# A change to a kernel

A Trainium2 kernel in raw Bass. Each change is traced through the code before it is run; then its result is given, and at the end why.

## The inputs

From the reference program:

~~~python
D_MODEL = 1024
BATCH = 1
SEQ = 1024
DEPTH = 1
DEC_BATCH = 8
DEC_SEQ = 1
PAST_LEN = 2048
PAGE_SIZE = 128
NSA_HEADS = 8
NSA_KV_HEADS = 2
NSA_GROUP = NSA_HEADS // NSA_KV_HEADS
HEAD_DIM = 64
ROPE_DIM = HEAD_DIM // 4
ROPE_THETA = 500000.0
CMP_BLOCK = 32
CMP_STRIDE = 16
SEL_BLOCK = 64
SEL_TOPN = 16
WINDOW = 512
Q_BLOCK = 128
FORCE_BONUS = 1000.0
N_NSA_ROWS = 4
DN_HEADS = 4
DN_HEAD_DIM = 128
DN_WIDTH = DN_HEADS * DN_HEAD_DIM
DN_CONV = 4
DN_CHUNK = 64
N_GROUPS = 4
EXPERTS_PER_GROUP = 8
N_EXPERTS = N_GROUPS * EXPERTS_PER_GROUP
TOP_K = 2
D_EXPERT = 512
MOE_BLOCK = 128
EPS = 1e-6
NSA_Q_COLS = NSA_HEADS * HEAD_DIM
NSA_KV_COLS = NSA_KV_HEADS * HEAD_DIM
SPLIT_SIZES = (NSA_Q_COLS,) + (NSA_KV_COLS,) * 6 + (NSA_HEADS * 3, 3 * DN_WIDTH, DN_HEADS, DN_HEADS, DN_WIDTH, D_MODEL, D_MODEL)
IN_COLS = sum(SPLIT_SIZES)
kernel_name = 'hybrid_nsa_gdn_hmoe_step'
~~~

The reference program's inputs, by name, type and shape:

~~~text
x_prompt: float32 [1, 1024, 1024]
x_sample: float32 [8, 1, 1024]
cache_nsa: float32 [1, 160, 128, 4, 2, 64]
page_table: int32 [8, 16]
state_win: float32 [1, 8, 512, 2, 2, 64]
state_dn_conv: float32 [1, 8, 3, 1536]
state_dn_S: float32 [1, 8, 4, 128, 128]
norm_mix: float32 [1, 1024]
w_in: float32 [1, 1024, 5408]
q_norm: float32 [1, 64]
k_norm: float32 [1, 3, 64]
cmp_pos: float32 [1, 2, 32, 64]
w_cmp: float32 [1, 2, 32, 64, 64]
dn_conv_w: float32 [1, 4, 1536]
dn_A_log: float32 [1, 4]
dn_dt_bias: float32 [1, 4]
dn_norm: float32 [1, 128]
w_proj_a: float32 [1, 512, 1024]
w_proj_b: float32 [1, 512, 1024]
w_out: float32 [1, 1024, 1024]
norm_ffn: float32 [1, 1024]
w_router_g: float32 [1, 1024, 4]
b_router_g: float32 [1, 4]
w_router_e: float32 [1, 1024, 32]
b_router_e: float32 [1, 32]
w_gate: float32 [1, 32, 1024, 512]
w_up: float32 [1, 32, 1024, 512]
w_down: float32 [1, 32, 512, 1024]
~~~

## The kernel

This version passes the check below. Parts that the changes do not touch are left out, as marked.

~~~python
from contextlib import ExitStack
import numpy as np
import concourse.bass as bass
from concourse import mybir
F32 = mybir.dt.float32
I32 = mybir.dt.int32
ALU = mybir.AluOpType
ACT = mybir.ActivationFunctionType
AX = mybir.AxisListType
P = 128
D = 1024
KD = D // P
TP = 1024
TS = 8
TT = TP + TS
NT = TP // P
PAST = 2048
PAGE = 128
NPAGE = PAST // PAGE
WIN = 512
NH, NKV, HD = 8, 2, 64
ROT = 8
DH, DD = 4, 128
DW = DH * DD
NE, NG, EPG = 32, 4, 8
FE = 512
EPS = 1e-6
BIG = 1e30
NCP = 63
NCS = 127
NSEL = 33
# ... lines 32 to 38 stand in the diff
def constants():
    cols, where, at = [], {}, 0
    def put(name, a):
        nonlocal at
        full = np.zeros((P, int(np.prod(a.shape[1:]))), np.float32)
        full[:a.shape[0]] = a.reshape(a.shape[0], -1)
        cols.append(full)
        where[name] = (at, full.shape[1])
        at += full.shape[1]
    i = np.arange(P)
    put("ident", np.eye(P))
    put("ones", np.ones((P, P)))
    put("tri", (i[:, None] <= i[None, :]) * 1.0)
    put("strictT", (i[:, None] < i[None, :]) * 1.0)
    put("upper", np.where(i[None, :] >= i[:, None], BIG, 0.0))
    put("lower", np.where(i[None, :] < i[:, None], -BIG, 0.0))
    for s in (1, 2, 4, 8, 16, 32, 64):
        m = (i[:, None] // (2 * s) == i[None, :] // (2 * s)) & (i[:, None] // s % 2 == 1) & (i[None, :] // s % 2 == 0)
        put(f"level{s}", m * 1.0)
    inv = (np.float32(500000.0) ** (-np.arange(ROT, dtype=np.float32) / np.float32(ROT))).astype(np.float32)
    def angles(pos):
        return (pos.astype(np.float32)[..., None] * inv).astype(np.float32)
    pos = np.concatenate([np.arange(TP).reshape(NT, P), np.full((1, P), PAST)]).T
    put("cos", np.cos(angles(pos)))
    put("sin", np.sin(angles(pos)))
    put("ccos", np.cos(angles(16 * i + 31)))
    put("csin", np.sin(angles(16 * i + 31)))
    put("causal", np.where(i[None, :] > i[:, None], -BIG, 0.0))
    put("edge", np.where(i[None, :] <= i[:, None], -BIG, 0.0))
    n = np.arange(64)
    put("cmpmask", np.where(16 * n[None, None, :] + 31 > np.arange(TP).reshape(NT, P).T[:, :, None], -BIG, 0.0))
    put("cmpvalid", (i[:, None] >= 31) * 1.0)
    n, s = np.arange(NCS), np.arange(NSEL)
    put("ovl", ((16 * n[:, None] <= 64 * s + 63) & (16 * n[:, None] + 31 >= 64 * s)) * 1.0)
    put("bonus", np.tile(np.where((s == 0) | (s == 32) | (s == 31), 1000.0, 0.0), (64, 1)))
    h = np.arange(64)
    put("group", (h[:, None] // 4 == h[None, :] // 4) * 1.0)
    put("seq", (h[:, None] // 8 == np.arange(8)[None, :]) * 1.0)
    put("mhalf", np.full((P, 16), -0.5))
    put("eid", np.tile(np.arange(NE, dtype=np.float32), (P, 1)))
    put("blk", np.tile(128.0 * np.arange(NT + 1), (P, 1)))
    put("blkid", np.tile(1.0 * np.arange(MAXBLK), (P, 1)))
    put("tokvalid", (i[:, None] < TS) * 1.0)
    tok = np.arange(9 * P).reshape(9, P).T
    put("tok", np.stack([tok - TT] * 2, 2))
    return np.concatenate(cols, axis=1).astype(np.float32), where
CONST, WHERE = constants()
class Layout:
    def __init__(self, nc):
        self.nc = nc
        self.n = 0
        self.signals = Signals(nc)
    def at(self, name, offset, shape, dt=F32):
        self.n += 1
        return self.nc.alloc_sbuf_tensor_at(f"{name}_{self.n}", shape, dt, offset=offset)
class Signals:
    def __init__(self, nc):
        self.nc, self.made = nc, []
    def named(self, prefix):
        def sem(name):
            self.made.append(self.nc.alloc_semaphore(prefix + name))
            return self.made[-1]
        return sem
    def renew(self):
        self.nc.clear_and_free_semaphores(self.made)
        self.nc.all_engine_barrier()
        self.made = []
class Region:
    def __init__(self, L, start, end):
        self.L, self.start, self.end = L, start, end
    def __call__(self, name, shape, dt=F32):
        size = int(np.prod(shape[1:])) * (2 if dt == mybir.dt.bfloat16 else 4)
        r = self.L.at(name, self.start, shape, dt)
        self.start += (size + 31) // 32 * 32
        assert self.start <= self.end, (name, self.start, self.end)
        return r
BASE = 16512
A_HT = BASE
A_CONST = A_HT + KD * TT * 4
A_OB = A_CONST + ((CONST.shape[1] * 4 + 31) // 32) * 32
A_R = A_OB + DH * TT * 4
A_RS = A_R + NT * RW * 4
# ... lines 121 to 198 left out
class Steps:
    def __init__(self, engine, semaphore):
        self.engine, self.semaphore, self.n = engine, semaphore, 0
    def __call__(self, ins):
        self.n += 1
        ins.then_inc(self.semaphore, 1)
        self.engine.wait_ge(self.semaphore, self.n)
def block_project(nc, L, PS, C, w_in, hT, R, Rs, dnT, state_conv, conv_w, A_log, dt_bias, q_norm, k_norm, state_win, ab_p, ab_s,
                  out_conv_p, out_conv_s, kv_p, kv_s, win_p, win_s):
    NC = 12
    NR = 4 + 3 * TS
    ctx = ExitStack()
    with ctx:
# ... lines 212 to 214 left out
        rows_loaded, rows_tp, tail_tp, tail_copied, conv_done, silu_done, sq_done, sum_done, sum_copied, root_done, bcast_done, unit_done = map(
            sem, ("rows_loaded", "rows_tp", "tail_tp", "tail_copied", "conv", "silu", "sq", "sum", "sum_copied", "root", "bcast", "unit"))
# ... lines 217 to 228 left out
        par, y, z = F("decay_par", [P, 8]), F("decay_y", [P, NT, 4]), F("decay_z", [P, NT, 4])
        taps = F("conv_taps", [P, NC, NR])
        sq = F("q_sq", [P, 2, 12, HD])
        tail = L.at("conv_tail", A_RS, [P, NC * P])[32:43, :]
# ... lines 233 to 235 left out
        units, first = [], []
        for c, (pieces, at) in enumerate(loads):
            width = sum(b - a for a, b in pieces)
            first.append(len(units))
            if at is not None:
# ... lines 241 to 250 left out
        ends = first[1:] + [len(units)]
# ... lines 252 to 258 left out
        for c in range(NC):
            j, x = c // 4, c % 4
            silu_at[first[DN + j + 1] + (3 * x + 2 if j < 2 else x + 1)] = c
        sum_at = {i + 2: c for i, c in silu_at.items() if c < 8}
        norms = [(c, j, t0, n) for c in range(8) for j, (t0, n) in enumerate(((0, 512), (512, 512), (TP, TS)))]
        norm_at = {first[Z] + 3 + k: range(4 * k, 4 * k + 4) for k in range(6)}
# ... lines 265 to 270 left out
        def _(sp):
# ... lines 272 to 297 left out
            sp.dma_start(out_conv_p, tail[0:3, :]).then_inc(stored, 16)
            sp.dma_start(out_conv_s[:, 2, :], tail[3:3 + TS, :]).then_inc(stored, 16)
            sp.wait_ge(stored, 16 * 8)
        @block.tensor
        def _(pe):
# ... lines 303 to 335 left out
            for i, (c, m_rows, n, m, t, _) in enumerate(units):
# ... lines 337 to 341 left out
                for k in range(KD):
                    if m is None:
# ... lines 344 to 350 left out
                if i - 1 in first[DN + 1:]:
                    last_rows(first.index(i - 1) - DN - 1)
# ... lines 353 to 384 left out
        def _(pool):
            for c, n, x in cases:
                pool.wait_ge(act_copied, first[2] + c + 1)
# ... lines 388 to 408 left out
        def _(dve):
# ... lines 410 to 459 left out
            def keep_rows(j):
                dve.wait_ge(tail_tp, j + 1)
                nc.vector.tensor_copy(tail[:, 512 * j:512 * j + 512], PS[7][0:3 + TS, :]).then_inc(tail_copied, 1)
# ... lines 463 to 880 left out
def block_gate_compress(nc, L, PS, C, dnT, Os, R, Rs, dn_norm, obT, gates_p, gates_s, qT, kT, cmp_pos, w_cmp, cpos, kv_cmp):
    ctx = ExitStack()
    with ctx:
        sem = L.signals.named("h_")
        gain_loaded, silu_done, zg_done, sq_done, ss_done, mean_done, r_done, y_done, y_tp_done, ob_copied, dve_step = map(
            sem, ("gain", "silu", "zg", "sq", "ss", "mean", "r", "y", "y_tp", "ob_copied", "dve_step"))
# ... lines 887 to 1023 left out
def load_pair_weights(nc, engine, w_cmp, W, loaded):
    for i in range(2):
        for t in range(2):
            for a in range(2):
                engine.dma_start(W[64 * t:64 * t + 64, i, :, a, :],
# ... lines 1029 to 1077 left out
def block_attend_prompt(nc, L, PS, C, qT, kT, kcT, kv_cmp, R, gates, oaT):
# ... lines 1079 to 1081 left out
    with ctx:
# ... lines 1083 to 1098 left out
        def pieces(i):
            segments = []
            for branch, first in ((1, 0), (2, window(i))):
                segments.append([[(branch, a, k, min(4, i + 1 - k), 0)] for a, k in enumerate(range(first, i + 1, 4))])
# ... lines 1103 to 1114 left out
        def quads(i):
            sel = [(1, g, SEL + k * P, P, k) for k in range(i + 1) for g in range(2)]
            rest = [(2, g, at(i, 2, k), P, k) for k in range(window(i), i + 1) for g in range(2)]
            rest += [(0, g, CMP, NCP, 0) for g in range(2)]
            a, b = ([x[n:n + 4] for n in range(0, len(x), 4)] for x in (sel, rest))
# ... lines 1120 to 1128 left out
        on_act = [n == 0 and q is not None for u, k, n, q in stream]
        real = [sum(1 for s in stream[:f] if s[3] is not None) for f in range(len(stream) + 1)]
# ... lines 1131 to 1138 left out
        def _(pe):
# ... lines 1140 to 1167 left out
            def turn(f):
# ... lines 1169 to 1173 left out
                if quad is None:
# ... lines 1175 to 1184 left out
            def weigh(f):
                if f < 0 or stream[f][3] is None:
# ... lines 1187 to 1192 left out
                for x, (branch, g, at, keys, kt) in enumerate(quad):
                    if branch == 0:
                        v, first, last = kv_cmp[0:NCP, 1, 64 * g:64 * g + 64], True, True
                    else:
                        c = (VS0, VW0)[branch - 1] + 64 * g
                        v, first, last = R[:, kt, c:c + 64], kt == (0, window(i))[branch - 1], kt == i
                    ins = nc.tensor.matmul(PS[6 + u % 2][64 * g:64 * g + 64, branch * P:(branch + 1) * P], v,
                                           PT[real[f] % RING][0:keys, x * P:(x + 1) * P], start=first, stop=last)
# ... lines 1201 to 1212 left out
        def copy_quad(engine, f):
            u, k, n, quad = stream[f]
            engine.wait_ge(tp_done, f + 1)
# ... lines 1216 to 1218 left out
            if quad is None:
                if u >= 2:
                    engine.wait_ge(fin_done, u - 1)
                put(Bt[u % 2], src[:, 0:3 * P]).then_inc(done, 1)
                return
            if real[f] >= RING:
                engine.wait_ge(pv_done, real[f] - RING + 1)
# ... lines 1226 to 1381 left out
def block_cache_keys(nc, L, PS, C, cache, pages, w_cmp, cpos, qbd, kcs, vcs):
    HP = NPAGE // 2
    ctx = ExitStack()
    with ctx:
# ... lines 1386 to 1400 left out
        def copies(engine, parity, done):
            def copy(b, n):
                half, q = n // 6, n % 6
                engine.wait_ge(tp_done, QS * b + n + 1)
# ... lines 1405 to 1407 left out
                if b >= 2:
                    engine.wait_ge(half_done if q < 4 else s_done, b - 1)
# ... lines 1410 to 1417 left out
            def halves(b):
                engine.wait_ge(half_done, b + 1)
                if b:
                    engine.wait_ge(kv_done, b)
# ... lines 1422 to 1426 left out
            def sums(b):
                engine.wait_ge(kv_done, b + 1)
# ... lines 1429 to 1443 left out
        def _(sp):
            for s, (b, half) in enumerate(steps):
                if s >= 3:
                    sp.wait_ge(tp_done, 6 * (s - 2))
                for p in range(HP):
                    page = sp.value_load(pages[0:1, NPAGE * b + HP * half + p:NPAGE * b + HP * half + p + 1], min_val=0, max_val=cache.shape[0] - 1)
# ... lines 1450 to 1507 left out
def block_attend_sample(nc, L, PS, C, cache, pages, state_win, kcsT, vcs, qbd, snew, g64, sw, Rs, oaT):
    ctx = ExitStack()
    with ctx:
# ... lines 1511 to 1530 left out
        def load_values(queue, first, end, loaded):
            for n in range(first, end):
                b, p = n // NPAGE, n % NPAGE
                v = v_lo[:, b] if b < 4 else v_hi[:, b - 4]
                page = queue.value_load(pages[0:1, n:n + 1], min_val=0, max_val=cache.shape[0] - 1)
# ... lines 1536 to 1720 left out
def block_out(nc, L, PS, C, x_p, x_s, w_out, norm_ffn, w_rg, w_re, b_rg, b_re, mixed, x1, h2_rows, logits, y_p, y_s):
    ctx = ExitStack()
    with ctx:
# ... lines 1724 to 1736 left out
        wr = Y("o_wr", [P, KD, NG + NE])
        bias = Y("o_bias", [P, NG + NE])
# ... lines 1739 to 1747 left out
        def _(sp):
            for t, n in tiles:
# ... lines 1750 to 1753 left out
                if t == 0:
# ... lines 1755 to 1757 left out
                    sp.dma_start(wr[:, :, NG:NG + NE], w_re.rearrange("(k p) n -> p k n", p=P)).then_inc(small_loaded, 16)
                    sp.dma_start(bias[:, 0:NG], b_rg.unsqueeze(0).to_broadcast([P, NG])).then_inc(small_loaded, 16)
                    sp.dma_start(bias[:, NG:NG + NE], b_re.unsqueeze(0).to_broadcast([P, NE])).then_inc(small_loaded, 16)
# ... lines 1761 to 1769 left out
        def _(pe):
# ... lines 1771 to 1779 left out
            for t, n in tiles:
# ... lines 1781 to 1793 left out
                for k in range(KD):
                    ins = nc.tensor.matmul(PS[6 + t % 2][0:n, 0:NG + NE], h2T[:, t % 2, k, 0:n], wr[:, k, :], start=(k == 0), stop=(k == KD - 1))
                ins.then_inc(lg_done, 1)
        @block.vector
        def _(dve):
# ... lines 1799 to 1801 left out
            def copy_logits(t, n):
                dve.wait_ge(lg_done, t + 1)
                nc.vector.tensor_tensor(logits[0:n, t, :], PS[6 + t % 2][0:n, 0:NG + NE], bias[0:n, :], ALU.add).then_inc(lg_copied, 1)
# ... lines 1805 to 1858 left out
def block_route(nc, L, PS, C, logits, weight, tokens, slot_weight, blocks, weights):
# ... lines 1860 to 1862 left out
    with ctx:
        sem = L.signals.named("t_")
        step_sem, exp_in, exp_done, a_ready, rank_done, iota_done, iota_ready, hot_ready, table_done = map(
            sem, ("step", "exp_in", "exp", "a_ready", "rank", "iota", "iota_ready", "hot_ready", "table"))
        load_gate_and_up, load_down = weights[5:]
        Y = Region(L, A_HT, A_CONST)
        g, e = logits[:, :, 0:NG], logits[:, :, NG:NG + NE]
# ... lines 1870 to 1872 left out
        le, tmp, tmp2 = N("le", NE), N("tmp", NE), N("tmp2", NE)
        oh = [N("oh1", NE), N("oh2", NE)]
        m1, m2, ei = N("m1", 1), N("m2", 1), N("ei", 1)
        A = N("A", NE)
        before = Y("t_before", [P, NT1 + 1, NE])
        ex, w1 = N("ex", 1), N("w1", 1)
        count, over, end, end2, shift, eid128 = (Y("t_" + s, [P, NE]) for s in ("count", "over", "end", "end2", "shift", "eid128"))
        cmpb = Y("t_cmp", [P, NE, NT])
        eb = Y("t_eb", [P, MAXOVER, NE])
        ebs = Y("t_ebs", [P, MAXOVER])
        slotf, pos, base = N("slotf", 2), N("pos", 2), N("base", 2)
        iota, blk128 = Y("t_iota", [P, P]), Y("t_blk128", [P, MAXBLK])
        Z = Region(L, A_W + 49152, A_OA)
        hot, eq, val = Z("t_hot", [P, 2 * NT1, P]), Z("t_eq", [P, 2 * NT1, MAXBLK]), Z("t_val", [P, 2 * NT1, 2, MAXBLK])
        far = Y("t_far", [P, MAXBLK])
# ... lines 1888 to 1890 left out
        def _(dve):
# ... lines 1892 to 1900 left out
            V.memset(tokens[:, MAXBLK:MAXBLK + 2, 0], TT)
            V.memset(tokens[:, MAXBLK:MAXBLK + 2, 1], TS)
            V.tensor_copy(blocks[0:1, 0:NE], C["eid"][0:1, :])
# ... lines 1904 to 1913 left out
            first_max(le[:, :, :], NE, ei, oh[0][:, :, :], tmp[:, :, :], m1)
            step(V.scalar_tensor_tensor(tmp2[:, :, :], oh[0][:, :, :], -3.0 * BIG, le[:, :, :], ALU.mult, ALU.add))
            first_max(tmp2[:, :, :], NE, ei, oh[1][:, :, :], tmp[:, :, :], m2)
            V.tensor_tensor(ex[:, :, :], m2[:, :, :], m1[:, :, :], ALU.subtract).then_inc(exp_in, 1)
            step(V.tensor_tensor(A[:, :, :], oh[0][:, :, :], oh[1][:, :, :], ALU.add))
            step(V.tensor_tensor(A[:, NT, :], A[:, NT, :], C["tokvalid"].to_broadcast([P, NE]), ALU.mult))
# ... lines 1920 to 1932 left out
            step(V.tensor_copy(count[:, :], PS[1][:, 0:NE]))
            step(V.tensor_tensor(cmpb[:, :, :], count[:, :].unsqueeze(2).to_broadcast([P, NE, NT]), C["blk"][:, 1:NT1].unsqueeze(1).to_broadcast([P, NE, NT]), ALU.is_gt))
            step(V.tensor_reduce(over[:, :], cmpb[:, :, :], AX.X, ALU.add))
            cur, nxt = over, end
            for s in (1, 2, 4, 8, 16):
                V.tensor_copy(nxt[:, 0:s], cur[:, 0:s])
                step(V.tensor_tensor(nxt[:, s:NE], cur[:, s:NE], cur[:, 0:NE - s], ALU.add))
                cur, nxt = nxt, (end2 if nxt is end else end)
            step(V.tensor_tensor(shift[:, :], cur[:, :], over[:, :], ALU.subtract))
            step(V.scalar_tensor_tensor(shift[:, :], shift[:, :], float(NE - 1), C["eid"], ALU.add, ALU.subtract))
            step(V.tensor_scalar(shift[:, :], shift[:, :], float(P), None, ALU.mult))
            rank = PS[0][:, 0:NT1 * NE].rearrange("p (t e) -> p t e", e=NE)
            step(V.tensor_scalar(tmp[:, :, :], rank, float(P), None, ALU.is_ge))
            step(V.tensor_tensor(tmp[:, :, :], tmp[:, :, :], shift[:, :].unsqueeze(1).to_broadcast([P, NT1, NE]), ALU.mult))
            step(V.tensor_tensor(tmp[:, :, :], tmp[:, :, :], eid128[:, :].unsqueeze(1).to_broadcast([P, NT1, NE]), ALU.add))
            step(V.tensor_tensor(tmp[:, :, :], rank, tmp[:, :, :], ALU.add))
            for k in range(2):
                step(V.tensor_tensor(tmp2[:, :, :], tmp[:, :, :], oh[k][:, :, :], ALU.mult))
                step(V.tensor_reduce(slotf[:, :, k], tmp2[:, :, :], AX.X, ALU.add))
            step(V.tensor_scalar(pos[:, :, :], slotf[:, :, :], 1.0 / P, 0.5 / P - 0.5, ALU.mult, ALU.add))
            step(V.tensor_scalar(pos[:, :, :], pos[:, :, :], ROUND, None, ALU.add))
            step(V.tensor_scalar(base[:, :, :], pos[:, :, :], -ROUND, float(P), ALU.add, ALU.mult))
            step(V.tensor_tensor(pos[:, :, :], slotf[:, :, :], base[:, :, :], ALU.subtract))
            dve.wait_ge(iota_ready, 1)
            posc, basec = (x[:, :, :].rearrange("p t k -> p (t k)").unsqueeze(2) for x in (pos, base))
            m = 2 * NT1 // PARTS
            for i in range(PARTS):
                r = slice(m * i, m * i + m)
                V.tensor_tensor(hot[:, r, :], iota[:, :].unsqueeze(1).to_broadcast([P, m, P]), posc[:, r].to_broadcast([P, m, P]), ALU.is_equal)
                step(V.tensor_tensor(eq[:, r, :], blk128[:, :].unsqueeze(1).to_broadcast([P, m, MAXBLK]), basec[:, r].to_broadcast([P, m, MAXBLK]), ALU.is_equal))
                for c, x in enumerate((C["tok"], weight[:, :, :].rearrange("p t k -> p (t k)"))):
                    ins = V.tensor_tensor(val[:, r, c, :], eq[:, r, :], x[:, r].unsqueeze(2).to_broadcast([P, m, MAXBLK]), ALU.mult)
                ins.then_inc(hot_ready, 1)
            step(V.tensor_tensor(eb[:, :, :], cur[:, :].unsqueeze(1).to_broadcast([P, MAXOVER, NE]), C["blkid"][:, 0:MAXOVER].unsqueeze(2).to_broadcast([P, MAXOVER, NE]), ALU.is_le))
            step(V.tensor_reduce(ebs[:, :], eb[:, :, :], AX.X, ALU.add))
            V.tensor_scalar(blocks[0:1, NE:NE + MAXOVER], ebs[0:1, :], float(NE - 1), None, ALU.min)
            V.tensor_scalar(blocks[0:1, MAXBLK:MAXBLK + 1], cur[0:1, NE - 1:NE], float(NE), None, ALU.add)
            dve.wait_ge(table_done, 1)
            V.tensor_scalar(tokens[:, 0:MAXBLK, 0], PS[3][:, 0:MAXBLK], float(TT), None, ALU.add)
            step(V.tensor_scalar(far[:, :], PS[3][:, 0:MAXBLK], float(-TS), 4096.0, ALU.is_lt, ALU.mult))
            V.scalar_tensor_tensor(tokens[:, 0:MAXBLK, 1], PS[3][:, 0:MAXBLK], float(TS), far[:, :], ALU.add, ALU.add)
            V.tensor_copy(slot_weight[:, :], PS[3][:, MAXBLK:2 * MAXBLK])
        @block.sync
        def _(sp):
            load_gate_and_up(sp, 0, 0)
            load_down(sp, 0, 0)
        @block.scalar
        def _(act):
            act.wait_ge(iota_done, 1)
            nc.scalar.copy(iota[:, :], PS[2][:, 0:P]).then_inc(iota_ready, 1)
            act.wait_ge(exp_in, 1)
            nc.scalar.activation(ga[:, :, :], ga[:, :, :], ACT.Exp).then_inc(exp_done, 1)
            act.wait_ge(exp_in, 2)
            nc.scalar.activation(ex[:, :, :], ex[:, :, :], ACT.Exp).then_inc(exp_done, 1)
        @block.tensor
        def _(pe):
            nc.tensor.matmul(PS[2][:, 0:P], C["ones"], C["strictT"], start=True, stop=True).then_inc(iota_done, 1)
            pe.wait_ge(a_ready, 1)
            cols = lambda x: x.rearrange("p t e -> p (t e)")
            nc.tensor.matmul(PS[0][:, 0:NE * NT1], C["strictT"], cols(A[:, :, :]), start=True, stop=False)
            nc.tensor.matmul(PS[0][:, 0:NE * NT1], C["ones"], cols(before[:, 0:NT1, :]), start=False, stop=True)
            nc.tensor.matmul(PS[1][:, 0:NE], C["ones"], before[:, NT1, :], start=True, stop=True).then_inc(rank_done, 1)
            for i in range(2 * NT1):
                n = P if i < 2 * NT else TS
                if i % (2 * NT1 // PARTS) == 0:
                    pe.wait_ge(hot_ready, i // (2 * NT1 // PARTS) + 1)
                ins = nc.tensor.matmul(PS[3][:, 0:2 * MAXBLK], hot[0:n, i, :], val[0:n, i, :, :].rearrange("p c b -> p (c b)"), start=(i == 0), stop=(i == 2 * NT1 - 1))
            ins.then_inc(table_done, 1)
def block_experts(nc, L, PS, C, weights, h2_rows, tokens, slot_weight, blocks, y_p, y_s):
    ctx = ExitStack()
    with ctx:
        sem = L.signals.named("f_")
        counts_opened = sem("counts_opened")
        wg, wu, wd, gu_loaded, d_loaded, load_gate_and_up, load_down = weights
        (x_loaded, stored, gidx_ready, sidx_ready, tp_done, xT_act, xT_dve, gu_done, silu_done, a_done, atp_done,
         aT_done, down_done, out_act, out_dve, out_free, scale_ready) = ([sem(n + str(i)) for i in range(2)] for n in (
             "x_loaded", "stored", "gidx", "sidx", "tp", "xT_act", "xT_dve", "gu", "silu", "a", "atp",
             "aT", "down", "out_act", "out_dve", "out_free", "scale"))
        T = Region(L, A_HT, A_CONST)
        x = [T(f"f_x{i}", [P, D]) for i in range(2)]
        xT = [T(f"f_xT{i}", [P, KD, P]) for i in range(2)]
        sg, a = T("f_sg", [P, FE]), T("f_a", [P, FE])
        aT = T("f_aT", [P, 4, P])
        out = [T(f"f_out{i}", [P, D]) for i in range(2)]
        scale = [T(f"f_scale{i}", [P, 8]) for i in range(2)]
        gidx, sidx = (L.at(f"f_idx{i}", A_W + 98304 + 416 + 32 * i, [P, 2, 2], I32) for i in range(2))
        block = ctx.enter_context(nc.Block())
# ... lines 2020 to 2038 stand in the diff
            for pair in (gu_done, down_done, tp_done, out_act, out_dve, out_free):
                for s in pair:
# ... lines 2041 to 2047 stand in the diff
                load_gate_and_up(sp, par, e)
                sp.wait_ge(down_done[par], u)
                load_down(sp, par, e)
            each_block(sp, load)
        @block.gpsimd
        def _(pool):
            turn = pool.alloc_register("turn")
            def gather(par, count, b):
                nc.gpsimd.tensor_copy(gidx[:, par, :], tokens[:, bass.ds(b, 1), :].rearrange("p b c -> p (b c)")).then_inc(gidx_ready[par], 1)
                pool.wait_ge(counts_opened, 1)
                pool.wait_ge(gidx_ready[par], count)
                pool.indirect_dma_start(out=x[par][:, :], out_offset=None, in_=h2_rows,
                                        in_offset=bass.IndirectOffsetOnAxis(ap=gidx[:, par, 0:1], axis=0)).then_inc(x_loaded[par], 16)
            def gather_next(par, u, u_next, b):
                pool.wait_ge(tp_done[1 - par], u_next)
                pool.reg_mov(turn, u_next)
                count = pool.snap(turn)
                gather(1 - par, count, b + 1)
            def scatter(par, u):
                b = 2 * u - 2 + par
                nc.gpsimd.tensor_copy(scale[par][:, 0:1], slot_weight[:, bass.ds(b, 1)]).then_inc(scale_ready[par], 1)
                nc.gpsimd.tensor_copy(sidx[:, par, :], tokens[:, bass.ds(b, 1), :].rearrange("p b c -> p (b c)")).then_inc(sidx_ready[par], 1)
                pool.wait_ge(sidx_ready[par], u)
                pool.wait_ge(out_act[par], u + 1)
                pool.reg_mov(turn, u + 1)
                count = pool.snap(turn)
                pool.wait_ge(counts_opened, 1)
                pool.wait_ge(out_dve[par], count)
                for c, y in enumerate((y_p, y_s)):
                    pool.indirect_dma_start(out=y, out_offset=bass.IndirectOffsetOnAxis(ap=sidx[:, par, c:c + 1], axis=0), in_=out[par][:, :], in_offset=None,
                                            bounds_check=y.shape[0] - 1, oob_is_err=False, compute_op=ALU.add).then_inc(stored[par], 16)
                pool.wait_ge(stored[par], 32 * u)
                pool.sem_inc(out_free[par], 1)
            gather(0, 1, 0)
            n = each_block(pool, gather_next, scatter)
            pool.wait_ge(x_loaded[0], n // 2 * 16 + 16)
            pool.wait_ge(x_loaded[1], (n + 1) // 2 * 16)
        @block.tensor
        def _(pe):
            def transpose_rows(par, u):
                pe.wait_ge(x_loaded[par], 16 * u)
                for k in range(KD):
                    ins = nc.tensor.transpose(PS[k // 4][:, (k % 4) * P:(k % 4 + 1) * P], x[par][:, k * P:(k + 1) * P], C["ident"])
                ins.then_inc(tp_done[par], 1)
            def gate_and_up(par, u, u_next, b):
                pe.wait_ge(xT_act[par], u)
                pe.wait_ge(xT_dve[par], u)
                pe.wait_ge(gu_loaded[par], 32 * u)
                for w, bank in ((wg, 2), (wu, 3)):
# ... lines 2097 to 2102 stand in the diff
                pe.wait_ge(out_act[1 - par], u + par)
                pe.wait_ge(out_dve[1 - par], u + par)
                for half in range(2):
                    for k in range(4):
# ... lines 2107 to 2113 stand in the diff
                ins.then_inc(atp_done[par], 1)
            transpose_rows(0, 1)
            each_block(pe, gate_and_up, down, transposes)
        @block.scalar
        def _(act):
            def copy_rows(par, u):
                act.wait_ge(tp_done[par], u + 1)
                nc.scalar.copy(xT[par][:, 0:4, :], PS[0][:, :].rearrange("p (k n) -> p k n", k=4)).then_inc(xT_act[par], 1)
# ... lines 2122 to 2134 stand in the diff
                dve.wait_ge(tp_done[par], u + 1)
                nc.vector.tensor_copy(xT[par][:, 4:8, :], PS[1][:, :].rearrange("p (k n) -> p k n", k=4)).then_inc(xT_dve[par], 1)
# ... lines 2137 to 2149 stand in the diff
            each_block(dve, times_up, copy_out, copies)
def load_constants(nc, L, table):
    t = L.at("constants", A_CONST, [P, CONST.shape[1]])
    with nc.semaphore("constants_loaded") as loaded, nc.Block() as block:
        @block.sync
        def _(sp):
            sp.dma_start(t[:, :], table).then_inc(loaded, 16)
            sp.wait_ge(loaded, 16)
    return {name: t[:, a:a + n] for name, (a, n) in WHERE.items()}
def build(nc, I, O):
    L = Layout(nc)
    whole = nc.alloc_psum_tensor("psum", [P, 4096], F32)
    PS = [whole[:, 512 * i:512 * i + 512] for i in range(8)] + [whole[:, :]]
    C = load_constants(nc, L, I["shape_constants"])
    hT = L.at("hT", A_HT, [P, KD, TT])
    R = L.at("R", A_R, [P, NT, RW])
    Rs = L.at("Rs", A_RS, [TS, RW])
    block_norm(nc, L, PS, C, I["x_prompt"], I["x_sample"], I["norm_mix"][0], hT)
    dnT = L.at("dnT", A_DN, [P, 12, TT])
    ab_p = L.at("ab_p", A_END - 512, [P, NT, 8])
    ab_s = L.at("ab_s", A_END - 256, [TS, 1, 8])
    rows = lambda ap: ap.rearrange("b t i g d -> b t (i g d)")
    block_project(nc, L, PS, C, I["w_in"][0], hT, R, Rs, dnT, I["state_dn_conv"][0], I["dn_conv_w"][0], I["dn_A_log"][0], I["dn_dt_bias"][0],
                  I["q_norm"][0], I["k_norm"][0], rows(I["state_win"][0]), ab_p, ab_s, O["conv_prompt"][0, 0], O["conv_sample"][0],
                  rows(O["kv_prompt"][0])[0], rows(O["kv_sample"][0])[:, 0], rows(O["win_prompt"][0])[0], rows(O["win_sample"][0]))
    obT = L.at("obT", A_OB, [P, DH, TT])
    Os = L.at("Os", A_OS, [TS, DW])
    block_delta(nc, L, PS, C, dnT, ab_p, O["S_prompt"][0, 0])
    block_delta_sample(nc, L, PS, C, I["state_dn_S"][0], dnT, ab_s, Os, O["S_sample"][0])
    L.signals.renew()
    S = Region(L, A_SMALL, A_END)
    gates_p, gates_s = S("gates_p", [P, NT, 24]), S("gates_s", [TS, 24])
    cpos, kv_cmp, kcT = S("cpos", [P, 2, P]), S("kv_cmp", [64, 2, P]), S("kcT", [P, 1, 64])
    qT, kT = L.at("qT", A_QT, [P, 4, TT]), L.at("kT", A_KT, [P, 4, TT])
    oaT = L.at("oaT", A_OA, [P, 4, TT])
    block_gate_compress(nc, L, PS, C, dnT, Os, R, Rs, I["dn_norm"][0], obT, gates_p, gates_s, qT, kT, I["cmp_pos"][0], I["w_cmp"][0], cpos, kv_cmp)
    block_cmp_norm(nc, L, PS, C, I["k_norm"][0, 2], NCP, 1, kv_cmp[0:NCP, 0:1, :], kcT, A_FREE, A_SMALL)
    block_attend_prompt(nc, L, PS, C, qT, kT, kcT, kv_cmp, R, gates_p, oaT)
    L.signals.renew()
    Z = Region(L, A_FREE, A_SMALL)
    kcs, vcs, kcsT, qbd = Z("kcs", [P, TS, P]), Z("vcs", [P, TS, P]), Z("kcsT", [P, TS, P]), Z("qbd", [P, TS, 64])
    snew, g64 = Z("snew", [64, 2]), Z("g64", [64, 3])
    pages = Z("pages", [1, TS * NPAGE], I32)
    sw = L.at("sw", A_OA - 2080, [64, WIN + 1])
    block_window_keys(nc, L, PS, C, rows(I["state_win"][0]), I["page_table"], qT, kT, gates_s, qbd, snew, g64, pages, sw)
    cache = I["cache_nsa"][0].rearrange("n t i g d -> n t (i g d)")
    block_cache_keys(nc, L, PS, C, cache, pages, I["w_cmp"][0], cpos, qbd, kcs, vcs)
    block_cmp_norm(nc, L, PS, C, I["k_norm"][0, 2], NCS, TS, kcs[0:NCS, :, :], kcsT, A_R, A_RS, 4)
    block_attend_sample(nc, L, PS, C, cache, pages, rows(I["state_win"][0]), kcsT, vcs, qbd, snew, g64, sw, Rs, oaT)
    L.signals.renew()
    lo, hi = L.at("mixed_lo", A_R + 41856, [P, 4, TT]), L.at("mixed_hi", A_FREE, [P, 4, TT])
    mixed = [(lo, hi)[m // 4][:, m % 4, :] for m in range(KD)]
    block_merge(nc, L, PS, C, I["w_in"][0], I["w_proj_a"][0], I["w_proj_b"][0], hT, oaT, obT, mixed)
    K = Region(L, A_OB, A_R)
    logits, tokens, weight, blocks = K("logits", [P, NT + 1, NG + NE]), K("tokens", [P, MAXBLK + 2, 2], I32), K("weight", [P, NT + 1, 2]), K("blocks", [1, 64], I32)
    slot_weight = K("slot_weight", [P, MAXBLK])
    x1 = L.at("x1", A_R, [P, NT + 1, D])
    h2_rows = nc.dram_tensor("h2_rows", [TT + 1, D], F32, kind="Internal").ap()
    block_out(nc, L, PS, C, I["x_prompt"], I["x_sample"], I["w_out"][0], I["norm_ffn"][0], I["w_router_g"][0], I["w_router_e"][0],
              I["b_router_g"][0], I["b_router_e"][0], mixed, x1, h2_rows, logits, O["y_prompt"][0], O["y_sample"][:, 0])
    weights = expert_weights(L, I["w_gate"][0], I["w_up"][0], I["w_down"][0])
    block_route(nc, L, PS, C, logits, weight, tokens, slot_weight, blocks, weights)
    block_experts(nc, L, PS, C, weights, h2_rows, tokens, slot_weight, blocks, O["y_prompt"][0], O["y_sample"][:, 0])
_INS = ["x_prompt", "x_sample", "cache_nsa", "page_table", "state_win", "state_dn_conv", "state_dn_S",
        "norm_mix", "w_in", "q_norm", "k_norm", "cmp_pos", "w_cmp", "dn_conv_w", "dn_A_log", "dn_dt_bias", "dn_norm",
        "w_proj_a", "w_proj_b", "w_out", "norm_ffn", "w_router_g", "b_router_g", "w_router_e", "b_router_e",
        "w_gate", "w_up", "w_down"]
_OUTS = [("y_prompt", (1, TP, D)), ("y_sample", (TS, 1, D)), ("kv_prompt", (1, 1, TP, 4, NKV, HD)), ("kv_sample", (1, TS, 1, 4, NKV, HD)),
         ("win_prompt", (1, 1, WIN, 2, NKV, HD)), ("win_sample", (1, TS, WIN, 2, NKV, HD)),
         ("conv_prompt", (1, 1, 3, 3 * DW)), ("conv_sample", (1, TS, 3, 3 * DW)),
         ("S_prompt", (1, 1, DH, DD, DD)), ("S_sample", (1, TS, DH, DD, DD))]
def kernel(**inputs):
    import concourse.bacc as bacc
    from concourse.bass_utils import run_bass_kernel_spmd
    nc = bacc.Bacc("TRN2", target_bir_lowering=False, num_devices=1)
    arrays = {name: np.ascontiguousarray(inputs[name]) for name in _INS}
    arrays["shape_constants"] = CONST
    ins = {n: nc.dram_tensor(n, a.shape, mybir.dt.from_np(a.dtype), kind="ExternalInput").ap() for n, a in arrays.items()}
    outs = {n: nc.dram_tensor("out_" + n, shape, F32, kind="ExternalOutput").ap() for n, shape in _OUTS}
    build(nc, ins, outs)
    r = run_bass_kernel_spmd(nc, [arrays], core_ids=[0])
    return tuple(r.results[0]["out_" + n] for n, _ in _OUTS)
~~~

## The check

Each version is built for the chip and then run in the instruction-level simulator with its race detector on. The run must end, and the outputs must be finite and agree with the reference within bounds. A version can fail by a data race, a semaphore race, a deadlock, NaN or inf, wrong values, a read of memory that it has not written, or a refusal by the build. The simulator fills memory that was never written with NaN and refuses most reads of bytes that still belong to an earlier tile.

## Change 1, to the kernel above

~~~diff
--- before.py
+++ after.py
@@ -32,7 +32,6 @@
 MAXBLK = 48
 MAXOVER = 16
 ROUND = 12582912.0
-MINBLK = 32
 Q0, KC0, VC0, KS0, VS0, KW0, VW0, NG0 = 0, 512, 640, 768, 896, 1024, 1152, 1280
 QKV0, AB0, Z0, MA0, MB0 = 1304, 2840, 2848, 3360, 4384
 RAB, RZ, RW = 1304, 1312, 1824
@@ -2020,19 +2019,33 @@
         def each_block(engine, first=None, tail=None, rest=None):
             nothing = lambda *a: None
             first, tail, rest = first or nothing, tail or nothing, rest or nothing
-            n = engine.value_load(blocks[0:1, MAXBLK:MAXBLK + 1], min_val=MINBLK, max_val=MAXBLK)
+            n = engine.value_load(blocks[0:1, MAXBLK:MAXBLK + 1], min_val=NE, max_val=MAXBLK)
             first(0, 1, 1, 0)
             rest(0, 1, 1)
-            with engine.Fori(0, MAXBLK // 2) as i:
-                for par, b, number in ((1, 2 * i + 1, i + 1), (0, 2 * i + 2, i + 2)):
-                    with engine.If(b < n):
-                        first(par, number, i + 2, b)
-                    if tail is not nothing:
-                        with engine.If(b < n + 1):
-                            tail(1 - par, i + 1)
-                    if rest is not nothing:
+            def step(b, par, i):
+                first(par, i + 1 if par else i + 2, i + 2, b)
+                tail(1 - par, i + 1)
+                rest(par, i + 1 if par else i + 2, i + 2)
+            with engine.Fori(0, NE // 2 - 1) as i:
+                step(2 * i + 1, 1, i)
+                step(2 * i + 2, 0, i)
+            step(NE - 1, 1, NE // 2 - 1)
+            with engine.If(n < NE + 1):
+                tail(1, NE // 2)
+            with engine.If(n > NE):
+                with engine.Fori(NE // 2, MAXBLK // 2) as i:
+                    for par, b, number in ((0, 2 * i, i + 1), (1, 2 * i + 1, i + 1)):
                         with engine.If(b < n):
-                            rest(par, number, i + 2)
+                            first(par, number, i + 1 + par, b)
+                        if tail is not nothing:
+                            with engine.If(b < n + 1):
+                                tail(1 - par, i + par)
+                        if rest is not nothing:
+                            with engine.If(b < n):
+                                rest(par, number, i + 1 + par)
+                if tail is not nothing:
+                    with engine.If(n > MAXBLK - 1):
+                        tail(1, MAXBLK // 2)
             return n
         @block.sync
         def _(sp):
@@ -2041,7 +2054,7 @@
                     sp.sem_inc(s, 1)
             sp.sem_inc(counts_opened, 1)
             def load(par, u, u_next, b):
-                if isinstance(b, int):
+                if isinstance(b, int) and b == 0:
                     return
                 e = sp.value_load(blocks[0:1, bass.ds(b, 1)], min_val=0, max_val=NE - 1)
                 sp.wait_ge(gu_done[par], u)
@@ -2097,6 +2110,7 @@
                     for k in range(KD):
                         ins = nc.tensor.matmul(PS[bank][:, :], xT[par][:, k, :], w[par][:, k, :], start=(k == 0), stop=(k == KD - 1))
                 ins.then_inc(gu_done[par], 1)
+                transpose_rows(1 - par, u_next)
             def down(par, u):
                 pe.wait_ge(aT_done[par], u)
                 pe.wait_ge(d_loaded[par], 16 * u)
@@ -2107,7 +2121,6 @@
                         ins = nc.tensor.matmul(PS[5 + half][:, :], aT[:, k, :], wd[par][:, k, 512 * half:512 * half + 512], start=(k == 0), stop=(k == 3))
                 ins.then_inc(down_done[par], 1)
             def transposes(par, u, u_next):
-                transpose_rows(1 - par, u_next)
                 pe.wait_ge(a_done[par], u)
                 for k in range(4):
                     ins = nc.tensor.transpose(PS[4][:, k * P:(k + 1) * P], a[:, k * P:(k + 1) * P], C["ident"])
@@ -2122,13 +2135,14 @@
             def silu(par, u, u_next, b):
                 act.wait_ge(gu_done[par], u + 1)
                 nc.scalar.activation(sg[:, :], PS[2][:, :], ACT.Silu).then_inc(silu_done[par], 1)
+                copy_rows(1 - par, u_next)
             def copy_out(par, u):
                 act.wait_ge(out_free[par], u)
                 act.wait_ge(scale_ready[par], u)
                 act.wait_ge(down_done[par], u + 1)
                 nc.scalar.activation(out[par][:, 0:512], PS[5][:, :], ACT.Copy, scale=scale[par][:, 0:1]).then_inc(out_act[par], 1)
             copy_rows(0, 1)
-            each_block(act, silu, copy_out, lambda par, u, u_next: copy_rows(1 - par, u_next))
+            each_block(act, silu, copy_out)
         @block.vector
         def _(dve):
             def copy_rows(par, u):
@@ -2137,13 +2151,13 @@
             def times_up(par, u, u_next, b):
                 dve.wait_ge(silu_done[par], u)
                 nc.vector.tensor_tensor(a[:, :], sg[:, :], PS[3][:, :], ALU.mult).then_inc(a_done[par], 1)
+                copy_rows(1 - par, u_next)
             def copy_out(par, u):
                 dve.wait_ge(out_free[par], u)
                 dve.wait_ge(scale_ready[par], u)
                 dve.wait_ge(down_done[par], u + 1)
                 nc.vector.tensor_scalar(out[par][:, 512:1024], PS[6][:, :], scale[par][:, 0:1], None, ALU.mult).then_inc(out_dve[par], 1)
             def copies(par, u, u_next):
-                copy_rows(1 - par, u_next)
                 dve.wait_ge(atp_done[par], u)
                 nc.vector.tensor_copy(aT[:, :, :], PS[4][:, :].rearrange("p (k n) -> p k n", k=4)).then_inc(aT_done[par], 1)
             copy_rows(0, 1)
~~~

### Trace

1. Hunks in order.
 - `MINBLK` is dropped. `n` is loaded with `min_val=NE`.
 - `each_block` becomes: block 0; `Fori(0, 15)` of two unconditional `step` calls; `step(31, 1, 15)`; a tail for `n < 33`; an `If(n > 32)` holding `Fori(16, 24)` and a last tail.
 - The SP `load` skips only `b == 0`.
 - PE moves `transpose_rows(1 - par, u_next)` (PS[0], PS[1], `x`, `tp_done`) from `transposes` to the end of `gate_and_up`.
 - ACT and DVE move `copy_rows(1 - par, u_next)` (`xT`, `xT_act`, `xT_dve`) from the rest phase into `silu` and `times_up`.

2. `MINBLK` was 32 and `NE` is 32, so the bound is unchanged. In `block_route`, `blocks[.., MAXBLK]` is `cur[.., NE - 1] + float(NE)`, and `cur` is a sum of nonnegative counts. Hence n >= 32, and the unconditional blocks 0 to 31 are always real ones. The other use of the name would be in `each_block`, and that line is replaced.

3. Indices of the first loop. Block b has parity b % 2 and number b//2 + 1.
 - i=0: `step(1,1,0)` calls first(1,1,2,1), tail(0,1), rest(1,1,2). That is block 1, next block 2 (number 2), and tail of block 0.
 - `step(2,0,0)` calls first(0,2,2,2), tail(1,1): block 2, next block 3 (number 2), tail of block 1.
 - i=7: blocks 15 (number 8, next number 9) and 16 (number 9, next number 9), tails 14 and 15.
 - i=14: blocks 29 and 30, tails 28 and 29.
 - `step(31,1,15)`: first(1,16,17,31), tail(0,16), which is block 30. All agree.

4. Indices of the ending.
 - n=32: `n < 33` runs tail(1,16), block 31; the second If is skipped.
 - n=33: the second If is entered. i=16, b=32: first(0,17,17,32), tail(1,16), which is block 31, rest(0,17,17). b=33: first is skipped, `b < 34` runs tail(0,17), block 32. Later trips skip everything, since b >= 34.
 - n=40: b=39 calls first(1,20,21,39); b=40 (i=20) calls tail(1,20), block 39.
 - n=47: b=47 runs tail(0,24), block 46.
 - n=48: b=47 runs fully, then `n > 47` runs tail(1,24), block 47. Each block gets exactly one tail.

5. Does the integer 31 break a callee? `load` now proceeds at 31 with `bass.ds(31, 1)`, so block 31's weights are loaded; under the old test they would have been skipped and PE would wait at `32 * 16`. `gather_next` uses b+1 = 32 and `reg_mov(turn, 17)`, the form already used with the integer 1. `scatter(0,16)` forms b = 30 and `scatter(1,16)` forms 31. The largest gathered column is 48, and `tokens` has 50 columns. The largest scatter column is 47, within `slot_weight`'s 48.

6. SP has no tail, so `If(n < NE + 1)` encloses no instruction there, while the other tails are guarded. Either branch reaches the same place, so it has no effect on execution. Nothing printed shows an empty body or the `n > NE` comparison being refused; this remains a small build risk.

7. PS[0]/PS[1] reuse. PE in first(b) waits `xT_act[par] >= u` and `xT_dve[par] >= u`, signalled by the copies of block b out of those banks. Only after that come its matmuls and the new transposes of b+1. Block 0: `copy_rows(0,1)` gives xT_act[0]=1, then the transposes of block 1 write. Closed for every trip, the same waits serving ints and loop values. ACT then reads PS[2] and DVE PS[3] while PE writes banks 0 and 1: different banks.

8. `xT[1-par]` reuse. Copying b+1 overwrites what gate(b-1) read. The copy waits `tp_done[1-par] >= u_next + 1`, raised by the last transpose, issued after gate(b-1) and gate(b). The Trainium skill (TensorE: Matmul & The Clock Gate) says MATMULs complete in program order, so both are finished. The last transpose's increment therefore covers PS[0] and PS[1] too.

9. `sg` and `a`. Could silu(b+1) overwrite `sg` before times_up(b) reads it? silu(b+1) waits for gate(b+1). PE reaches that only after `pe.wait_ge(a_done[par], u)` in the rest phase of b, and `a_done` is on the multiply itself. PS[2] and PS[3] are covered by the same wait. `a` is rewritten at b+1 only after DVE's own `atp_done[par] >= u` for block b. Removing the copy from the front of `copies` removes none of these waits.

10. PS[4], `aT`, PS[5], PS[6]. Transposes of a(b) into PS[4] follow down(b-1), which waited `aT_done` of b-1, the copy from PS[4]. The aT copy of b waits `atp_done`, behind down(b-1) on PE. down(0,u) waits out_act[1] >= u, down(1,u) waits out_act[0] >= u+1; with the opening 1 both mean the previous block's output is copied. The same holds for out_dve.

11. Does the earlier transpose wait close a cycle? PE first(b) now needs gather(b+1), which Pool issues at gather_next(b).
 - Pool before that needs scatter(b-2), which needs copy_out(b-2), in the tails of step b-1 on ACT and DVE. Those need down(b-2), in PE's tail of step b-1. All precede first(b).
 - gather_next(b) waits for the transposes of b-1, issued by PE in first(b-2).
 - At b=0: `tp_done[1] >= 1` is met by SP's opening increment, gather(1) goes out, PE transposes block 1 and ACT and DVE copy it.
 - ACT copying b+1 before copy_out(b-1) waits only on PE work that precedes down(b-1). Pool's scatter(b-1), which raises `scale_ready`, comes after gather_next(b) and does not wait on ACT first.
 - SP: load(b) of gate weights follows `down_done` of b-3, from PE's tail of step b-2; its own wait is gu_done of b-2. No cycle.

12. Semaphore counts. Pool's wait `tp_done[1-par] >= u_next` cannot be overtaken by the next increment, because that transpose needs the gather behind the wait. ACT and DVE's wait for u_next + 1 precedes the next same-parity transposes, which sit behind xT_act/xT_dve of b+2. `gu_done[par] >= u` on SP precedes gate(par,u), which needs SP's load. SP's opening increments precede `counts_opened`; the first gather waits for it, and PE's first `tp_done` follows that gather. out_free rises only by a scatter waiting for both output copies.

13. Exit. After the last block n-1, gather(n) is still made, transposed and copied, now in the first phase under the same condition `b < n`. Pool waits x_loaded[0] >= n//2*16+16: n=32 gives 272 = 17 gathers (blocks 0,2..32). x_loaded[1] >= 16*16 = 256, 16 gathers. Both match.

14. Weighing. The riskiest new access is PE's earlier write of PS[0]/PS[1] in step b, closed by the `xT_act` and `xT_dve` waits at the head of `gate_and_up`; the peeled block 31 and both tails count correctly. What is left is SP's empty conditional and the new comparison form. The forecast is that the version runs to the end with the same values.

Verdict before the run: it passes the check (chance of passing: 88 in 100).

### Result

The version passed the check. It also gave the right result on a Trainium2 chip.

## Why change 1 passed

A near version deadlocked:

~~~text
DeadlockException: Deadlock detected!
simulate(): machine quiescent with 44 timeline(s) still parked — deadlock:
  core 0 I-17467: parked on SemWait { wait: SyncWait { sync_type: semaphore, id: 170, ant_name: Some("f_out_act0"), wait_mode: sem_ge_imm, wait_value: Some(17), wait_reg: None }, receive_overhead_ns: 8 }
  core 0 I-17844: parked on SemWait { wait: SyncWait { sync_type: semaphore, id: 131, ant_name: Some("f_gu_loaded1"), wait_mode: sem_ge_imm, wait_value: Some(512), wait_reg: None }, receive_overhead_ns: 29 }
[cut]
~~~

From that version to this one:

~~~diff
--- before.py
+++ after.py
@@ -33,5 +33,4 @@
 MAXOVER = 16
 ROUND = 12582912.0
-MINBLK = 32
 Q0, KC0, VC0, KS0, VS0, KW0, VW0, NG0 = 0, 512, 640, 768, 896, 1024, 1152, 1280
 QKV0, AB0, Z0, MA0, MB0 = 1304, 2840, 2848, 3360, 4384
@@ -2056,5 +2055,5 @@
             sp.sem_inc(counts_opened, 1)
             def load(par, u, u_next, b):
-                if isinstance(b, int):
+                if isinstance(b, int) and b == 0:
                     return
                 e = sp.value_load(blocks[0:1, bass.ds(b, 1)], min_val=0, max_val=NE - 1)
~~~

The weak place is the peeled call `step(NE - 1, 1, NE // 2 - 1)`. It passes the Python integer 31 as `b`. In the older loop only block 0 was an integer, so SP's `if isinstance(b, int): return` skipped just the block that `block_route` had already loaded with `load_gate_and_up(sp, 0, 0)` and `load_down(sp, 0, 0)`. With the peel, that test would also skip block 31. The added `and b == 0` keeps its loads.

The near version differs in that test, and in an unused `MINBLK`. Odd blocks 1 to 29 are 15 loads, which bring `f_gu_loaded1` to 480. PE's `pe.wait_ge(gu_loaded[par], 32 * u)` for block 31 (u = 16) asks for 512, the printed value. PE stops there, before the tail that computes block 30's output. `f_out_act0` therefore never reaches 17. The waiter with 17 is likely Pool's `pool.wait_ge(out_act[par], u + 1)` in `scatter(0, 16)`. The message names no engine.

The rule comes from the code: a wait for a count needs every increment issued. The moved transposes stay safe because PE waits on `xT_act` and `xT_dve` before rewriting PS[0] and PS[1], and `tp_done` sits on the last transpose. The Trainium skill's TensorE page states that MATMULs complete in program order.

The trace in hindsight. Step 5 decided it: it named the skipped load of block 31 and PE's wait at `32 * 16`, which is 512, the value in the message. Steps 7 to 12 close the moved transposes and copies.

Step 6 says "the other tails are guarded"; the `tail(1 - par, i + 1)` inside `step` has no guard. Step 12 says "out_free rises only by a scatter"; SP's opening `sp.sem_inc(s, 1)` also raises it once per parity. Neither alters the outcome.

Step 14 ranks the PS[0]/PS[1] write as riskiest, while the near version shows the integer test to be a break that really occurs. The result settles the doubt over SP's empty conditional and the `n > NE` comparison: both build.

To carry over. When a loop trip is peeled so that its index becomes a Python integer, check every callee that tests the index's type, and recount the semaphore increments that this trip must supply.
